# A change to a kernel

A Trainium2 kernel in raw Bass. Each change is traced through the code before it is run; then its result is given, and at the end why.

## The inputs

From the reference program:

~~~python
D_MODEL = 1024
BATCH = 1
SEQ = 1024
DEPTH = 2
GLA_HEADS = 4
GLA_DK = 32
GLA_DV = 64
GLA_RANK = 16
GLA_GATE_TEMP = 16.0
DIFF_HEADS = 4
DIFF_HD = 64
DIFF_DV = 2 * DIFF_HD
HGRN_HEADS = 4
HGRN_DK = 64
HGRN_DV = 64
CHUNK = 16
Q_BLOCK = 128
ROPE_THETA = 10000.0
EPS = 1e-6
F_FLOOR = 1e-30
GLA_W = GLA_HEADS * GLA_DV
DIFF_W = DIFF_HEADS * DIFF_DV
HGRN_W = HGRN_HEADS * HGRN_DV
MIX_W = GLA_W + DIFF_W + HGRN_W
IN_SIZES = (
    GLA_HEADS * GLA_DK, GLA_HEADS * GLA_DK, GLA_W, GLA_W, GLA_RANK, GLA_RANK,
    DIFF_HEADS * 2 * DIFF_HD, DIFF_HEADS * 2 * DIFF_HD, DIFF_W, DIFF_W,
    HGRN_HEADS * HGRN_DK, HGRN_HEADS * HGRN_DK, HGRN_HEADS * HGRN_DK, HGRN_W, HGRN_W,
)
IN_W = sum(IN_SIZES)
DEPTH_2 = 1
CHUNK_2 = 64
PLE_DIM = 256
D_MIX = D_MODEL
D_CONV = D_MIX // 2
D_LRU = D_MIX - D_CONV
CONV_HEADS = 8
LRU_HEADS = 8
LRU_HEAD_DIM = D_LRU // LRU_HEADS
CONV_WIDTH = 31
LRU_CONV_WIDTH = 4
LRU_C = 8.0
N_GROUPS = 4
EXPERTS_PER_GROUP = 8
TOP_K = 2
def setup_inputs(seed=0):
    out = dict(first_inputs(seed))
    for name, value in second_inputs(seed + 1).items():
        if name != "x":
            out[name + "_2"] = value
    return out
def setup_inputs(seed=0):
    import zlib
    import numpy as np
    out = dict(_drawn_inputs(seed))
    spreads = {}
    factors = {'conv_dw_b_2': 3.787,
     'conv_ln_g_2': 3.069,
     'conv_ln_b_2': 5.168,
     'lru_b_r_2': 46.23,
     'lru_b_i_2': 29.845,
     'b_group_2': 5.073,
     'b_expert_2': 5.536,
     'g_ple_2': 8.0,
     'g_ple_proj_2': 3.886}
    for name, (base, spread) in spreads.items():
        noise = np.random.default_rng([zlib.crc32(name.encode()), seed]).standard_normal(out[name].shape)
        drawn = base * np.exp(spread * noise) if base else spread * noise
        out[name] = __import__('jax').numpy.asarray(drawn.astype(out[name].dtype))
    for name, factor in factors.items():
        out[name] = (out[name] * factor).astype(out[name].dtype)
    return out
~~~

## The kernel

This version passes the check below. Parts that the changes do not touch are left out, as marked.

~~~python
from contextlib import ExitStack
import math
import numpy as np
import concourse.bass as bass
from concourse import mybir
F32 = mybir.dt.float32
I32 = mybir.dt.int32
U32 = mybir.dt.uint32
ALU = mybir.AluOpType
ACT = mybir.ActivationFunctionType
AX = mybir.AxisListType
P = 128
D = 1024
SEQ = 1024
DEPTH = 2
KT = D // P
TT = SEQ // P
HALF = 512
EPS = 1e-6
F_FLOOR = 1e-30
GLA_HEADS, GLA_DK, GLA_DV, GLA_RANK, GATE_TEMP = 4, 32, 64, 16, 16.0
DIFF_HEADS, DIFF_HD = 4, 64
# ... lines 23 to 28 left out
C_PRE, C_BA, C_GLAN, C_HGRNN, C_LB, C_FLAG, C_DN, C_N = 0, 8, 10, 11, 12, 16, 17, 18
R_POST, R_LQ, R_LINIT, R_N = 0, 1024, 1280, 1282
S_LQ, S_LINIT, S_N = 0, 256, 258
K_ID, K_H, K_COS, K_SIN, K_LM, K_NH, K_EPS, K_N = 0, 128, 256, 1280, 2304, 3200, 3201, 3202
# ... lines 33 to 36 left out
    def wait(self, eng, key):
        eng.wait_ge(self.sem, self.order[key])
    def all(self, eng):
        eng.wait_ge(self.sem, len(self.order))
class Chain:
    def __init__(self, eng, sem):
        self.eng, self.sem, self.n = eng, sem, 0
    def did(self, ins):
        self.n += 1
        ins.then_inc(self.sem, 1)
        return self.n
    def wait(self, n=None):
        self.eng.wait_ge(self.sem, self.n if n is None else n)
    def link(self, ins):
        self.did(ins)
        self.wait()
def rsqrt_of_mean(nc, chain, out, total, n, minus_half):
    chain.link(nc.gpsimd.tensor_scalar(out, total, 1.0 / n, EPS, ALU.mult, ALU.add))
    return nc.gpsimd.tensor_tensor(out, out, minus_half, ALU.pow)
# ... lines 56 to 58 left out
        last = nc.scalar.activation(to[32 * j:32 * j + 32], src[other:other + 32], ACT.Copy, scale=1.0 if j % 2 else -1.0)
    return last
def layer_front(nc, S, tag, x_tile, col, hT, K, wv_dram, rows, cols, vt, small, first_loads, params, roots):
    with ExitStack() as ctx:
        sb = lambda name, shape, dt=F32: ctx.enter_context(nc.sbuf_tensor(tag + name, shape, dt))
# ... lines 64 to 78 left out
        with nc.Block() as block:
# ... lines 80 to 129 left out
            def _(dve):
                if params:
                    dve.wait_ge(params[2], 48)
                for t in range(TT):
# ... lines 134 to 138 left out
                    root = (rstd if roots is None else roots)[:, t:t + 1]
# ... lines 140 to 191 left out
def gated_scans(nc, S, ctx, tag, l, w_in, wa2, wt, s_w, hT, vt, gt, qk, y_dram, K, cols):
# ... lines 193 to 206 left out
    banks = list(head)
# ... lines 208 to 211 left out
    sb = lambda name, shape, dt=F32: ctx.enter_context(nc.sbuf_tensor(tag + name, shape, dt))
# ... lines 213 to 217 left out
    G = sb("gs_G", [P, NU, 2, TT])
# ... lines 219 to 303 left out
    def tensor(pe):
# ... lines 305 to 335 left out
        def scores(u, v, g):
# ... lines 337 to 340 left out
            for i in range(4):
                at = (4 * f + i) * P
# ... lines 343 to 425 left out
    def norm_root(act, u, vt):
# ... lines 427 to 430 left out
        nc.scalar.activation(rt[:], slot("n", u, vt)[:].rearrange("p a n -> p (a n)"), ACT.Sqrt, scale=1.0 / GLA_DV,
                             bias=K[:, K_EPS:K_EPS + 1]).then_inc(n_root.sem, 1)
# ... lines 433 to 537 left out
        last = nc.vector.tensor_tensor(half(yo, f), half(yo, f), half(rt[:], f), ALU.mult)
        if f == 1:
            last.then_inc(y_done.sem, 1)
    def vector(dve):
        c = Chain(dve, s_chain)
        V = nc.vector
# ... lines 544 to 599 left out
        def states(u):
# ... lines 601 to 609 left out
            for i in range(TT - 1):
                for d in range(2):
                    n = i if d == 0 else TT - 1 - i
                    j, at = where(d, n)
# ... lines 614 to 635 left out
        def finish(u):
            for vt in range(units[u]["nv"]):
                m = fin.index((u, vt))
                o_sq.wait(dve, (u, vt))
                gain = cols[:, C_GLAN:C_GLAN + 1] if u == 0 else cols[:, C_HGRNN:C_HGRNN + 1]
                gno = (0, 2, 3)[u] + vt
                bank_read.wait(dve, (f"g{gno}", 1))
                if m:
                    dve.wait_ge(s_yo, 16 * m)
                V.scalar_tensor_tensor(yo, slot("o", u, vt)[:].rearrange("p a n -> p (a n)"), gain, gate[:, gno % 2],
                                       ALU.mult, ALU.mult).then_inc(o_used.sem, 1)
                if u + 1 < NU and vt == units[u]["nv"] - 1:
                    prepare(u + 1)
                if m < len(fin) - 1:
                    n_root.wait(dve, (u, vt))
                    c.link(V.reciprocal(rt[:], rt[:]))
                    o_used.wait(dve, (u, vt))
                    V.tensor_tensor(yo, yo, rt[:], ALU.mult).then_inc(y_done.sem, 1)
# ... lines 654 to 699 left out
    last = fin[-1]
# ... lines 701 to 710 left out
def layer_attend(nc, S, ctx, tag, scans, wqk_dram, w_out, x_tile, x_out, hT, vt, gt, qk01, small, y_dram, post_dram, K, roots):
    N = len(ATT_STEPS)
    turns = [(h, w, f) for h in range(2, 4) for w in range(2) for f in range(2)]
    sb = lambda name, shape, dt=F32: ctx.enter_context(nc.sbuf_tensor(tag + name, shape, dt))
# ... lines 715 to 737 left out
    s_s, s_m, s_e, s_w2, s_t2, s_wT, s_pv, s_y, s_yt, s_ye, s_c = (
# ... lines 739 to 758 left out
    with nc.Block() as block:
# ... lines 760 to 785 left out
        def _(pool):
# ... lines 787 to 791 left out
            for g in range(END + 1):
# ... lines 793 to 796 left out
                at = product_at(g)
# ... lines 798 to 899 left out
        def _(act):
# ... lines 901 to 912 left out
            def exponentials(g, c):
# ... lines 914 to 916 left out
                nc.scalar.activation(e[:, g % 2, c, :], ps_s[c], ACT.Exp,
                                     bias=st[:, g, c:c + 1], scale=DIFF_HD ** -0.5,
                                     accum_out=st[:, g, 2 + c:3 + c]).then_inc(s_e, 1)
            for g in range(END):
# ... lines 921 to 925 left out
                if 6 <= g < N + 6:
# ... lines 927 to 929 left out
                    if ha < 2:
                        to = y01[:, ha, ia * P:(ia + 1) * P]
                    else:
                        to = y23[:, ia % 2, ha - 2, :]
# ... lines 934 to 1026 left out
def bass_stack(nc, d, roots):
    x_all = nc.dram_tensor("x_layers", [DEPTH + 1, SEQ, D], F32, kind="Internal").ap()
    y_dram = nc.dram_tensor("mixed", [KT, P, SEQ], F32, kind="Internal").ap()
    with ExitStack() as ctx:
        sb = lambda name, shape, dt=F32: ctx.enter_context(nc.sbuf_tensor(name, shape, dt))
        K = sb("consts", [P, K_N])
# ... lines 1033 to 1046 left out
        for l in range(DEPTH):
            sems, tag = [], "uv"[l] + "_"
            def S(name):
                sems.append(nc.alloc_semaphore(name=tag + name))
                return sems[-1]
            with ExitStack() as lctx:
                sb = lambda name, shape, dt=F32: lctx.enter_context(nc.sbuf_tensor(tag + name, shape, dt))
                hT = sb("hT", [P, KT, SEQ])
# ... lines 1055 to 1079 left out
CT = D_CONV // P
CONV_W, LRU_W, LRU_C = 31, 4, 8.0
N_GROUPS, PER_GROUP = 4, 8
N_EXP = N_GROUPS * PER_GROUP
D_EXP = 512
FT = D_EXP // P
PLE = 256
# ... lines 1087 to 1092 left out
N_SLOTS = (N_PASS + N_OVER) * P
# ... lines 1094 to 1096 left out
ARENA = 20 * 2048
A_Y = CT * (CONV_W - 1 + SEQ) + CT * (LRU_W - 1 + SEQ)
A_X = A_Y + 2 * CT * SEQ
R2_FFN, R2_B, R2_PLE, R2_PROJ, R2_FIN, R2_N = 0, 1024, 1060, 2084, 3108, 4132
(K2_ONE, K2_MEAN, K2_TRI, K2_REV, K2_REVG, K2_E, K2_O, K2_TOK, K2_EPS, K2_REVC, K2_EC, K2_BASE, K2_CAP, K2_ERM, K2_I, K2_THR, K2_N) = (
    0, 128, 256, 384, 416, 420, 452, 468, 476, 477, 478, 479, 607, 735, 863, 991, 991 + N_SLOTS // P + 1)
def mixer(nc, S, arena, x_tile, w_dram, wr_dram, w_out_dram, hT, K, K2, cols, params, roots, zero, clear_extra):
# ... lines 1104 to 1115 left out
    with ExitStack() as ctx:
        sb = lambda name, shape, dt=F32: ctx.enter_context(nc.sbuf_tensor(name, shape, dt))
        taken = [0]
        def take(*shape):
            n = math.prod(shape)
            flat = arena[:, taken[0]:taken[0] + n]
            taken[0] += n
            if len(shape) == 1:
                return flat
            if len(shape) == 2:
                return flat.rearrange("p (a b) -> p a b", b=shape[1])
            return flat.rearrange("p (a b c) -> p a b c", b=shape[1], c=shape[2])
# ... lines 1128 to 1140 left out
        w_out = arena[:, 0:KT * D]
# ... lines 1142 to 1162 left out
        bank = lambda b: pp[use_no[b] % 4]
# ... lines 1164 to 1184 left out
        with nc.Block() as block:
# ... lines 1186 to 1211 left out
            def _(pool):
# ... lines 1213 to 1215 left out
                for tap in range(1, CONV_W):
# ... lines 1217 to 1219 left out
                    ins = nc.gpsimd.tensor_tensor(cb[:, j], cb[:, j], prod[:, tap % 3], ALU.add)
# ... lines 1221 to 1225 left out
            def _(pe):
                def turn(t):
                    normed(pe, t)
                    if t >= 2:
                        pe.wait_ge(h_ready, t - 1)
                    for k in range(KT):
                        last = nc.tensor.transpose(p_t[:, t % 2, k, :], xn[:, t % 4, k * P:(k + 1) * P], ident)
                    last.then_inc(x_turned, 1)
# ... lines 1234 to 1281 left out
            def _(act):
                def products(taps):
                    j = POOL_TILE
                    for tap in taps:
# ... lines 1286 to 1290 left out
                        to = prod[:, tap % 3] if tap else cb[:, j]
# ... lines 1292 to 1309 left out
                def conv_bias(j):
# ... lines 1311 to 1315 left out
                    nc.scalar.activation(cb[:, j], src, ACT.Identity,
                                         bias=cols[:, C2_CB + j:C2_CB + j + 1]).then_inc(c_ready.sem, 1)
                def short_bias(j):
                    lconv.wait(act, j)
                    nc.scalar.activation(xr[:, j], short_out(j), ACT.Identity,
                                         bias=cols[:, C2_LCB + j:C2_LCB + j + 1]).then_inc(xr_ready.sem, 1)
# ... lines 1322 to 1363 left out
                for j in tiles:
                    for w in range(2):
                        for f in range(2):
# ... lines 1367 to 1369 left out
                            nc.scalar.activation(half((ra, ia)[w][:, j], f), bank(b)[:], ACT.Sigmoid,
                                                 bias=cols[:, col:col + 1]).then_inc(gate_read.sem, 1)
                act.wait_ge(s_nl, 1)
                for j in tiles:
                    gate_read.wait(act, ("w", j, 0, 1))
                    nc.scalar.activation(th[:, j], ra[:, j], ACT.Tanh, scale=sp_[:, 3, j:j + 1]).then_inc(s_th, 1)
                for j in tiles:
                    act.wait_ge(s_th, j + 1)
                    nc.scalar.activation(ra[:, j], ra[:, j], ACT.Exp, scale=sp_[:, 5, j:j + 1]).then_inc(s_a, 1)
                for j in tiles:
                    nc.scalar.activation(th[:, j], th[:, j], ACT.Sqrt, scale=-1.0).then_inc(s_rt, 1)
                evacuate("l1")
                for j in tiles:
                    act.wait_ge(s_nrm, j + 1)
                    nc.scalar.activation(cb[:, j], cb[:, j], ACT.Silu, scale=cols[:, C2_LG + j:C2_LG + j + 1],
                                         bias=cols[:, C2_LB + j:C2_LB + j + 1]).then_inc(y_conv, 1)
# ... lines 1386 to 1388 left out
            def _(dve):
# ... lines 1390 to 1397 left out
                def conv(j, taps):
                    acc = conv_out[j]
                    for tap in taps:
                        src = ub[:, j, tap:tap + SEQ]
                        if tap:
                            c.wait(marks[j])
                            ins = nc.vector.scalar_tensor_tensor(acc, src, conv_col(tap, j), acc, ALU.mult, ALU.add)
# ... lines 1405 to 1411 left out
                def short_conv(j):
# ... lines 1413 to 1418 left out
                    for tap in range(LRU_W):
                        wcol = cols[:, C2_LW + tap * CT + j:C2_LW + tap * CT + j + 1]
                        src = xb[:, j, tap:tap + SEQ]
                        if tap:
                            c.wait()
                            ins = nc.vector.scalar_tensor_tensor(acc, src, wcol, acc, ALU.mult, ALU.add)
# ... lines 1425 to 1494 left out
                for j in tiles:
# ... lines 1496 to 1498 left out
                    c.link(nc.vector.scalar_tensor_tensor(i_, ra[:, j], 1.0, i_, ALU.add, ALU.mult))
                    dve.wait_ge(s_rt, j + 1)
                    c.link(nc.vector.tensor_tensor(i_, i_, th[:, j], ALU.mult))
                    c.link(nc.vector.tensor_tensor_scan(th[:, j], ra[:, j], i_, 0.0, ALU.mult, ALU.add))
# ... lines 1503 to 1505 left out
    return ap.rearrange("p (c k) -> p k c", k=parts)
class Programs:
# ... lines 1508 to 1514 stand in the diff
        taken = [0]
        def take(*shape):
            n = math.prod(shape)
            flat = space[:, taken[0]:taken[0] + n]
            assert taken[0] + n <= space.shape[1]
            taken[0] += n
            if len(shape) == 1:
                return flat
            if len(shape) == 2:
                return flat.rearrange("p (a b) -> p a b", b=shape[1])
            return flat.rearrange("p (a b c) -> p a b c", b=shape[1], c=shape[2])
        return take
# ... lines 1527 to 1533 stand in the diff
    hT = take(2, KT, P)
    ss = sb("nr_ss", [P, TT])
    rstd = sb("nr_r", [P, TT])
# ... lines 1537 to 1551 stand in the diff
    s_x, s_xo = [S(f"nr_x{i}") for i in range(NX)], [S(f"nr_xo{i}") for i in range(NX)]
    s_op, s_x3 = S("nr_op"), S("nr_x3")
    s_w, s_sq, s_rs, s_n, s_t, s_h, s_l, s_L, s_pc, s_c = (S("nr_w"), S("nr_sq"), S("nr_rs"), S("nr_n"), S("nr_t"),
        S("nr_h"), S("nr_l"), S("nr_L"), S("nr_pool"), S("nr_chain"))
    s_a, s_a2, s_M, s_cnt = S("nr_a"), S("nr_a2"), S("nr_M"), S("nr_cnt")
    G = lambda name, *shape: sb("nr_" + name, [P, *shape])
    gm, gs, oh4, em = G("gm", TT), G("gs", TT), G("oh4", TT, 4), take(TT, N_EXP)
# ... lines 1559 to 1565 left out
    E = slice(0, N_EXP)
    sl = G("sl", 2, TT)
    gx = G("gx", 4, TT)
# ... lines 1569 to 1574 stand in the diff
        def load_x(t):
# ... lines 1576 to 1582 stand in the diff
        sp.dma_start(wr[:], wr_dram).then_inc(s_w, 16)
        sp.dma_start(wp[:], w_ple).then_inc(s_wp, 16)
        for t in range(TT):
            sp.wait_ge(s_x3, t + 1)
            sp.dma_start(x3_dram[t * P:(t + 1) * P, :], xt[:, t % NX, :]).then_inc(s_xo[t % NX], 16)
            if t + NX < TT:
                sp.wait_ge(s_xo[t % NX], 16 * (t // NX + 1))
                sp.wait_ge(s_sq, t + 1)
                sp.wait_ge(s_n, t + 1)
# ... lines 1592 to 1598 stand in the diff
                act.wait_ge(s_sq, t)
            nc.scalar.activation(sq[:], xt[:, t % NX, :], ACT.Square, accum_out=ss[:, t:t + 1]).then_inc(s_sq, 1)
            act.wait_ge(s_et, t + 1)
            nc.scalar.activation(pT[:, t].rearrange("p k c -> p (k c)"), pl[1][:, 0:PLE], ACT.Copy).then_inc(s_ec, 1)
# ... lines 1603 to 1640 stand in the diff
        for k in range(KT):
            for f in range(2):
                last = nc.tensor.matmul(p_op[:, f * HALF:(f + 1) * HALF], y_of(k)[:, t * P:(t + 1) * P],
                                        w_out[:, k, f * HALF:(f + 1) * HALF], start=(k == 0), stop=(k == KT - 1))
        last.then_inc(s_op, 1)
    def turn(pe, t):
        pe.wait_ge(s_n, t + 1)
        if t:
            pe.wait_ge(s_h, t)
        for k in range(KT):
            last = nc.tensor.transpose(ps[:, k, :], xn[:, t % 2, k * P:(k + 1) * P], K[:, K_ID:K_ID + P])
        last.then_inc(s_t, 1)
    def embed_turn(pe, t):
        if t == 0:
            pe.wait_ge(s_pe, 16)
        else:
            pe.wait_ge(s_ec, t)
        for k in range(KP):
            last = nc.tensor.transpose(pl[1][:, k * P:(k + 1) * P], pt_[:, t, k * P:(k + 1) * P], K[:, K_ID:K_ID + P])
        last.then_inc(s_et, 1)
    def embed(pe, t):
        if t == 0:
            pe.wait_ge(s_wp, 16)
        if t >= 2:
            pe.wait_ge(s_esc, t - 1)
        pe.wait_ge(s_ec, t + 1)
        for k in range(KP):
            for f in range(2):
# ... lines 1669 to 1682 stand in the diff
            product(pe, t)
            if t:
                turn(pe, t - 1)
# ... lines 1686 to 1697 stand in the diff
        nc.tensor.matmul(pt[:, 1, 0:TT * N_EXP], K2[:, K2_ONE:K2_ONE + P], flat, start=True, stop=True)
        for t in range(TT):
            last = nc.tensor.matmul(pl[0][E, 0:1], M[:, t, :], K2[:, K2_ONE:K2_ONE + 1], start=(t == 0), stop=(t == TT - 1))
        last.then_inc(s_cnt, 1)
        embed(pe, 2)
        pe.wait_ge(s_cmp, 1)
        nc.tensor.matmul(pl[0][:, 64:64 + N_EXP], K2[E, K2_ONE:K2_ONE + P], cmpT[E, :], start=True, stop=True)
        nc.tensor.matmul(pl[1][E, 0:1], cmpT[E, :], K2[E, K2_ONE:K2_ONE + 1], start=True, stop=True).then_inc(s_rank, 1)
        pe.wait_ge(s_oh, 2)
        nc.tensor.matmul(pl[0][:, 0:N_EXP], K2[E, K2_BASE:K2_BASE + P], ohT[E, :], start=True, stop=True)
        nc.tensor.matmul(pl[0][:, 64:64 + N_EXP], K2[E, K2_CAP:K2_CAP + P], ohT[E, :], start=True, stop=True)
        nc.tensor.matmul(pl[0][:, 128:128 + N_EXP], K2[E, K2_ERM:K2_ERM + P], ohE[E, :], start=True, stop=True).then_inc(s_tab, 1)
# ... lines 1710 to 1727 stand in the diff
            dve.wait_ge(s_l, t - 1)
# ... lines 1729 to 1735 stand in the diff
            nc.vector.tensor_tensor(xt[:, t % NX, :], p_op[:], xt[:, t % NX, :], ALU.add).then_inc(s_x3, 1)
            if t:
                turned(dve, t - 1)
# ... lines 1739 to 1743 left out
            nc.vector.scalar_tensor_tensor(xn[:, t % 2, :].rearrange("p (k c) -> p k c", c=P), by_part(xt[:, t % NX, :], KT),
                                           rstd[:, t:t + 1], by_part(gain, KT), ALU.mult, ALU.mult).then_inc(s_n, 1)
# ... lines 1746 to 1750 left out
        dve.wait_ge(s_L, TT)
        V = nc.vector
# ... lines 1753 to 1775 left out
        V.tensor_tensor(M[:], oh[:, 0], oh[:, 1], ALU.add).then_inc(s_M, 1)
# ... lines 1777 to 1788 left out
        V.tensor_scalar(ohT[E, :], pl[0][E, 64:64 + N_EXP], K2[E, K2_EC:K2_EC + 1], None, ALU.is_equal).then_inc(s_oh, 1)
# ... lines 1790 to 1792 left out
        V.tensor_copy(R["order"], pl[0][:, 128:128 + N_EXP]).then_inc(R["ordered"], 1)
# ... lines 1794 to 1822 left out
        V.tensor_tensor(in_row[:], wide(at[:], P), down(K2[:, K2_I:K2_I + P], P), ALU.is_equal).then_inc(s_lists, 1)
# ... lines 1824 to 1830 left out
        V.tensor_copy(idx[:], pl[1][:, 0:NB]).then_inc(s_idx, 1)
# ... lines 1832 to 1851 left out
class Ahead:
    PLACE, TILES, WEIGHT_AT, ROWS_AT = 2048, 2, 14, 12
    def __init__(self, S, arena, x_dram, w_gate, rows_dram):
        at = lambda place, n: arena[:, place * self.PLACE:place * self.PLACE + n]
# ... lines 1856 to 1858 left out
        self.s_w, self.s_x, self.s_rows = [S("fn_w0"), S("fn_w1")], [S(f"fn_x{i}") for i in range(self.TILES)], S("fn_rows")
        self.x_dram, self.w_gate, self.rows_dram = x_dram, w_gate, rows_dram
    def load(self, sp, place_free):
# ... lines 1862 to 1866 left out
        for t in range(self.TILES):
            sp.dma_start(self.xt[t], self.x_dram[t * P:(t + 1) * P, :]).then_inc(self.s_x[t], 16)
        place_free(self.ROWS_AT + 1)
        for to, at in ((self.ple_gain, R2_PLE), (self.final_gain, R2_FIN)):
            sp.dma_start(to, self.rows_dram[:, at:at + D].broadcast_to([P, D])).then_inc(self.s_rows, 16)
def experts(nc, S, arena, w1, w3, w2, hf_dram, y_slots, R, idx, K, K2, y_of, w_out, ahead, routing):
    NR = 20
# ... lines 1874 to 1879 left out
    at = {key: i for i, key in enumerate(loads)}
    with ExitStack() as ctx:
        sb = lambda name, shape, dt=F32: ctx.enter_context(nc.sbuf_tensor(name, shape, dt))
        PLACE = KT * D_EXP // 2
        ring = arena[:, 0:NR * PLACE].rearrange("p (a n) -> p a n", n=PLACE)
# ... lines 1885 to 1892 left out
        p_1 = ctx.enter_context(nc.psum_tensor("ex_p1", [P, D_EXP], F32))
# ... lines 1894 to 1896 left out
        p_y = ctx.enter_context(nc.psum_tensor("ex_py", [P, D], F32))
        s_ring = [S(f"ex_w{i}") for i in range(NR)]
        s_g, s_o = [S("ex_g0"), S("ex_g1")], [S("ex_o0"), S("ex_o1")]
# ... lines 1900 to 1907 stand in the diff
        w13 = lambda n, j, k: ring[:, place(n, j, k // 4), k % 4 * D_EXP:(k % 4 + 1) * D_EXP]
        w2_ = lambda n, k, f: ring[:, place(n, 2, k // 2), k % 2 * D + f * HALF:k % 2 * D + (f + 1) * HALF]
        with nc.Block() as block:
            @block.sync
            def _(sp):
                route.sync(sp)
                sp.wait_ge(R["ordered"], 1)
                ids = {}
                for i, (n, j, p) in enumerate(loads):
                    if n not in ids:
                        r = RANK_ORDER[n]
                        ids[n] = sp.value_load(R["order"][0:1, r:r + 1], min_val=0, max_val=N_EXP - 1)
                    if i == FREE:
# ... lines 1921 to 1926 stand in the diff
                        if was == 2:
                            sp.wait_ge(y_part, 2 * last_pass[m] + before + 1)
                        else:
                            sp.wait_ge(h_part, 4 * last_pass[m] + 2 * was + before + 1)
                    part = slice(p * PLACE, (p + 1) * PLACE)
                    sp.dma_start(ring[:, i % NR, :], (w1, w3, w2)[j](ids[n])[:, part]).then_inc(s_ring[i % NR], 16)
# ... lines 1933 to 1938 left out
                ahead.load(sp, lambda p: place_free(max(i for i in range(len(loads)) if i % NR == p)))
            @block.gpsimd
            def _(pool):
                def gather(b):
                    if b == 0:
                        pool.wait_ge(s_idx, 1)
                        for t in range(2):
                            pool.wait_ge(s_st[t], 16 * TT // 2)
                    if b >= 2:
                        pool.wait_ge(x_turned, b - 1)
                    nc.gpsimd.indirect_dma_start(xe[:, b % 2, :], None, hf_dram,
                                                 bass.IndirectOffsetOnAxis(ap=idx[:, b:b + 1], axis=0)).then_inc(s_g[b % 2], 16)
# ... lines 1951 to 1954 left out
            def _(pe):
                def arrived(n, j, p):
                    i = at[n, j, p]
                    pe.wait_ge(s_ring[i % NR], 16 * (i // NR + 1))
# ... lines 1959 to 2000 left out
                route.tensor(pe)
                turn_x(0)
                for b in range(N_PASS):
# ... lines 2004 to 2008 left out
                    else:
                        route.embedded(pe)
# ... lines 2011 to 2013 left out
            def _(act):
                def copy_x(b):
                    act.wait_ge(x_turned, b + 1)
# ... lines 2017 to 2024 stand in the diff
                        act.wait_ge(h_mul, b)
                    nc.scalar.activation(sil[:], p_1[:], ACT.Silu).then_inc(h_act, 1)
                    if b + 1 < N_PASS:
                        copy_x(b + 1)
# ... lines 2029 to 2031 left out
                    nc.scalar.activation(hidT[:, b % 2], p_t, ACT.Copy).then_inc(h_read, 1)
                    if b:
                        act.wait_ge(y_read, b)
                        act.dma_start(y_slots(b - 1), ye[:, (b - 1) % 2]).then_inc(s_o[(b - 1) % 2], 16)
                act.wait_ge(y_read, N_PASS)
                act.dma_start(y_slots(N_PASS - 1), ye[:, (N_PASS - 1) % 2]).then_inc(s_o[(N_PASS - 1) % 2], 16)
# ... lines 2038 to 2056 left out
def extra_blocks(nc, S, arena, sems, w1, w3, w2, hf_dram, y_slots, idx, K, over):
    with ExitStack() as ctx:
        sb = lambda name, shape, dt=F32: ctx.enter_context(nc.sbuf_tensor(name, shape, dt))
        taken = [0]
        def take(n, inner=None):
            flat = arena[:, taken[0]:taken[0] + n]
            taken[0] += n
            return flat.rearrange("p (k n) -> p k n", n=inner) if inner else flat
# ... lines 2065 to 2079 left out
        s_i, s_t, s_r, s_h, s_a, s_m, s_y, s_e, s_o = (S("xb_i"), S("xb_t"), S("xb_r"), S("xb_h"),
# ... lines 2081 to 2084 left out
        with nc.If(n_over > 0):
            with nc.Fori(0, N_OVER) as o:
                with nc.If(n_over > o):
                    with nc.Block() as block:
                        @block.sync
                        def _(sp):
# ... lines 2091 to 2094 left out
                            sp.wait_ge(s_e, 1)
                            sp.dma_start(y_slots(o + N_PASS), ye[:]).then_inc(s_o, 16)
# ... lines 2097 to 2126 left out
                        def _(act):
                            act.wait_ge(s_t, 1)
                            nc.scalar.activation(xT[:], p_x[:], ACT.Copy).then_inc(s_r, 1)
# ... lines 2130 to 2132 left out
                            nc.scalar.activation(hidT[:], p_t[:], ACT.Copy).then_inc(s_r, 1)
                        @block.vector
                        def _(dve):
# ... lines 2136 to 2139 left out
                            dve.wait_ge(s_y, 1)
                            nc.vector.tensor_copy(ye[:], p_y[:]).then_inc(s_e, 1)
                    nc.all_engine_barrier()
# ... lines 2143 to 2149 stand in the diff
        taken = [0]
        def take(*shape):
            n = math.prod(shape)
            flat = arena[:, taken[0]:taken[0] + n]
            taken[0] += n
            if len(shape) == 1:
                return flat
            if len(shape) == 2:
                return flat.rearrange("p (a b) -> p a b", b=shape[1])
            return flat.rearrange("p (a b c) -> p a b c", b=shape[1], c=shape[2])
        wg, xt, em = ahead.wg, ahead.xt + [take(D) for _ in range(NB - 2)], take(NB, D)
        y = take(NB, 2, D)
# ... lines 2162 to 2167 stand in the diff
        p_g = [ctx.enter_context(nc.psum_tensor(f"fn_pg{i}", [P, D], F32)) for i in range(2)]
        s_w = ahead.s_w
        two = lambda n: [S(f"fn_{n}0"), S(f"fn_{n}1")]
        s_x, s_o = ahead.s_x + [S(f"fn_x{i}") for i in range(2, NB)], two("o")
        s_y = [ctx.enter_context(nc.semaphore(f"fn_y{i}")) for i in range(NB)]
        s_e = [S(f"fn_e{i}") for i in range(NB)]
# ... lines 2174 to 2178 left out
        with nc.Block() as block:
            @block.sync
            def _(sp):
                def load(t):
                    if t >= NB:
                        sp.wait_ge(s_f, t - NB + 1)
                    if t >= len(ahead.xt):
                        sp.dma_start(xt[t % NB], x_dram[t * P:(t + 1) * P, :]).then_inc(s_x[t % NB], 16)
                    sp.dma_start(em[:, t % NB], em_dram[t * P:(t + 1) * P, :]).then_inc(s_e[t % NB], 16)
                for t in range(TT):
# ... lines 2189 to 2194 stand in the diff
                def gather(t):
                    if t >= NB:
                        pool.wait_ge(s_ad, t - NB + 1)
                    for n in range(2):
                        nc.gpsimd.indirect_dma_start(y[:, t % NB, n, :], None, y_dram, bass.IndirectOffsetOnAxis(
                            ap=R["slots"][:, n, t:t + 1], axis=0)).then_inc(s_y[t % NB], 16)
                for t in range(NB):
                    gather(t)
                for n, t in norms:
                    squared.wait(pool, (n, t))
                    rsqrt_of_mean(nc, c, rs[:, n, t:t + 1], ss[:, n, t:t + 1], D, K[:, P:P + 1]).then_inc(s_rs, 1)
                    if n == 0 and t + NB < TT:
                        gather(t + NB)
            @block.tensor
            def _(pe):
                def turn(t):
                    pe.wait_ge(s_n, t + 1)
                    if t >= 2:
                        pe.wait_ge(s_r, t - 1)
                    for k in range(KT):
                        last = nc.tensor.transpose(p_t[t % 2][:, k, :], xn[:, t % 2, k * P:(k + 1) * P], ident)
                    last.then_inc(s_t, 1)
# ... lines 2217 to 2231 left out
            def _(act):
# ... lines 2233 to 2239 left out
                def turned(t):
# ... lines 2241 to 2243 left out
                    nc.scalar.activation(xT[:, t % 2], p_t[t % 2][:], ACT.Copy).then_inc(s_r, 1)
# ... lines 2245 to 2248 left out
                for t in range(TT):
# ... lines 2250 to 2260 left out
                    act.dma_start(out_dram[t * P:(t + 1) * P, :], fo[:, t % 2]).then_inc(s_o[t % 2], 16)
# ... lines 2262 to 2264 left out
            def _(dve):
                c = Chain(dve, s_c)
                V = nc.vector
                def front(t):
                    x = xt[t % NB]
                    dve.wait_ge(s_x[t % NB], 16 * (t // NB + 1))
                    dve.wait_ge(s_y[t % NB], 32 * (t // NB + 1))
                    c.link(V.scalar_tensor_tensor(x, y[:, t % NB, 0], R["gates"][:, 0, t:t + 1], x, ALU.mult, ALU.add))
                    V.scalar_tensor_tensor(x, y[:, t % NB, 1], R["gates"][:, 1, t:t + 1], x, ALU.mult, ALU.add).then_inc(s_ad, 1)
# ... lines 2274 to 2277 left out
                    V.scalar_tensor_tensor(xn[:, t % 2], x, rs[:, 0, t:t + 1], ahead.ple_gain,
                                           ALU.mult, ALU.mult).then_inc(s_n, 1)
                dve.wait_ge(ahead.s_rows, 32)
                front(0)
                front(1)
                for t in range(TT):
                    if t + 2 < TT:
# ... lines 2285 to 2290 stand in the diff
                    dve.wait_ge(s_x5, t + 1)
                    root_ready.wait(dve, (1, t))
                    if t >= 2:
                        dve.wait_ge(s_o[t % 2], 16 * (t // 2))
                    V.scalar_tensor_tensor(fo[:, t % 2], x, rs[:, 1, t:t + 1], ahead.final_gain,
                                           ALU.mult, ALU.mult).then_inc(s_f, 1)
def second_block(nc, d, x_dram, roots, out):
    hf = nc.dram_tensor("hf", [SEQ, D], F32, kind="Internal").ap()
    x3 = nc.dram_tensor("x_mixed", [SEQ, D], F32, kind="Internal").ap()
    y_slots = nc.dram_tensor("slot_results", [N_SLOTS, D], F32, kind="Internal").ap()
    em_dram = nc.dram_tensor("ple_embed", [SEQ, D], F32, kind="Internal").ap()
    tile_of = lambda ap: (lambda t: ap[t * P:(t + 1) * P, :])
    with ExitStack() as ctx:
        sems = []
        def S(name):
            s = ctx.enter_context(nc.semaphore(name))
            sems.append(s)
            return s
        sb = lambda c, name, shape, dt=F32: c.enter_context(nc.sbuf_tensor(name, shape, dt))
        K2 = sb(ctx, "consts2", [P, K2_N])
# ... lines 2311 to 2317 stand in the diff
        slot_rows = y_slots.rearrange("(b p) n -> b p n", p=P)
        def clear_extra(sp, sem):
            sp.dma_start(slot_rows[N_PASS:].rearrange("b p n -> p b n"),
                         zero[:].unsqueeze(1).broadcast_to([P, N_OVER, D])).then_inc(sem, 16)
        actx = ExitStack()
        arena = sb(actx, "arena", [P, ARENA])
# ... lines 2324 to 2327 left out
        with ExitStack() as m:
            hT = sb(m, "hT2", [P, KT, SEQ])
            w = d["w_in_2"]
            mixer(nc, S_early, arena, tile_of(x_dram), lambda off: w[:, off:off + P].rearrange("(k p) n -> p k n", p=P), d["wri"],
                  d["w_out_2"].rearrange("(k p) n -> p k n", p=P), hT, K, K2, cols, d, roots, zero, clear_extra)
# ... lines 2333 to 2335 left out
        y_of = lambda k: arena[:, A_Y + k * SEQ:A_Y + (k + 1) * SEQ]
        w_out = arena[:, 0:KT * D].rearrange("p (k n) -> p k n", n=D)
# ... lines 2338 to 2341 left out
        slots = lambda b: slot_rows[bass.ds(b, 1)].rearrange("o p n -> p (o n)")
        ahead = Ahead(S, arena, x3, d["w_gate"].rearrange("(k p) n -> p k n", p=P), d["rows2"])
        experts(nc, S, arena, w1, w3, w2, hf, slots, R, idx, K, K2, y_of, w_out, ahead,
# ... lines 2345 to 2351 stand in the diff
        x_all = bass_stack(nc, d, roots)
        second_block(nc, d, x_all[DEPTH], roots[:, DEPTH - 1], out.rearrange("b s d -> (b s) d"))
def constants():
# ... lines 2355 to 2358 left out
    c[:, K_EPS] = EPS
# ... lines 2360 to 2427 left out
    given.update(w_in_2=one["w_in"], w_out_2=one["w_out"], w1=one["w1"], w3=one["w3"], w2=one["w2"], w_ple=one["w_ple"],
                 w_gate=one["w_ple_gate"], p_2=one["p"][0])
# ... lines 2430 to 2436 left out
~~~

## The check

Each version is built for the chip and then run in the instruction-level simulator with its race detector on. The run must end, and the outputs must be finite and agree with the reference within bounds. A version can fail by a data race, a semaphore race, a deadlock, NaN or inf, wrong values, a read of memory that it has not written, or a refusal by the build. The simulator fills memory that was never written with NaN and refuses most reads of bytes that still belong to an earlier tile. The race detector takes semaphore waits and drains, with what follows from them, as order. Queue order serves between TensorE's matmuls and transposes, except in the row-tile case below; on another engine it does not order a compute instruction's write after an earlier compute instruction's read, whatever the distance. It also counts as data races, when nothing orders them, two engines on one PSUM bank and 32-partition quadrant, reads included; two matmuls from different row tiles of one tiling mode into one bank and quadrant; and two Pool instructions in which different Q7 cores both read or both write the same 16 partitions, the cores being counted from each operand's start partition. A wait on an engine's compute instruction covers its earlier compute instructions. Most reads of SBUF or PSUM bytes last written under another tensor's name are refused, padding included.

## Change 1, to the kernel above

~~~diff
--- before.py
+++ after.py
@@ -1508,7 +1508,7 @@
     def __init__(self, sync, gpsimd, tensor, scalar, vector, embedded, embeds_stored):
         self.sync, self.gpsimd, self.tensor, self.scalar, self.vector = sync, gpsimd, tensor, scalar, vector
         self.embedded, self.embeds_stored = embedded, embeds_stored
-def project_route(nc, S, ctx, first_half, second_half, y_of, w_out, in_row, banks, x_tile, x3_dram, hf_dram, wr_dram, p_dram, w_ple, em_dram,
+def project_route(nc, S, ctx, first_half, second_half, embed_space, y_of, w_out, in_row, banks, x_tile, x3_dram, hf_dram, wr_dram, p_dram, w_ple, em_dram,
                   rows_dram, K, K2, R, idx, s_st, s_idx):
     sb = lambda name, shape, dt=F32: ctx.enter_context(nc.sbuf_tensor(name, shape, dt))
     def taker(space):
@@ -1527,7 +1527,7 @@
     NX = 3
     xt = taker(first_half)(NX, D)
     take = taker(second_half)
-    gain, bias, proj_gain = take(D), take(N_GROUPS + N_EXP), take(D)
+    gain, bias = take(D), take(N_GROUPS + N_EXP)
     s_rows = S("nr_rows")
     sq = take(D)
     xn = take(2, D)
@@ -1537,15 +1537,9 @@
     wr = sb("nr_w", [P, KT, N_GROUPS + N_EXP])
     L = sb("nr_L", [P, TT, N_GROUPS + N_EXP])
     KP = PLE // P
-    wp = take(KP, D)
-    pt_ = take(TT, PLE)
-    pT = take(TT, KP, P)
-    em_ = take(2, D)
-    sqe = take(D)
     sse = sb("nr_sse", [P, TT])
-    rse = sb("nr_rse", [P, TT])
-    s_pe, s_wp, s_et, s_ec, s_e, s_esq, s_ers, s_esc, s_em = (S("nr_pe"), S("nr_wp"), S("nr_et"), S("nr_ec"), S("nr_e"),
-        S("nr_esq"), S("nr_ers"), S("nr_esc"), S("nr_em"))
+    s_pe, s_wp, s_et, s_ec, s_e, s_esq, s_esc = (S("nr_pe"), S("nr_wp"), S("nr_et"), S("nr_ec"), S("nr_e"),
+        S("nr_esq"), S("nr_esc"))
     s_eo = [S("nr_eo0"), S("nr_eo1")]
     p_op, ps, pl, pt = banks
     p_e = lambda t: pt[:].rearrange("p a n -> p (a n)") if t == TT - 1 else ps[:].rearrange("p k c -> p (k c)") if t % 2 else p_op[:]
@@ -1569,6 +1563,9 @@
     NB, NK = N_SLOTS // P, 2 * TT
     past, in_block, which, at = take(NK, NB + 1), take(NK, NB), G("which", NK), G("at", NK)
     s_lists, s_listed = S("nr_lists"), S("nr_listed")
+    take = taker(embed_space)
+    wp, pt_, pT = take(KP, D), take(TT, PLE), take(TT, KP, P)
+    em_, sqe = take(2, D), take(D)
     spread = lambda ap, n: ap.unsqueeze(2).broadcast_to([P, TT, n])
     across = lambda ap, n: ap.unsqueeze(1).broadcast_to([P, TT, n])
     def sync(sp):
@@ -1576,7 +1573,7 @@
             sp.dma_start(xt[:, t % NX, :], x_tile(t)).then_inc(s_x[t % NX], 16)
         load_x(0)
         load_x(1)
-        for to, at in ((gain, R2_FFN), (bias, R2_B), (proj_gain, R2_PROJ)):
+        for to, at in ((gain, R2_FFN), (bias, R2_B)):
             sp.dma_start(to, rows_dram[:, at:at + to.shape[1]].broadcast_to([P, to.shape[1]])).then_inc(s_rows, 16)
         load_x(2)
         sp.dma_start(pt_[:], p_dram.rearrange("(t p) n -> p t n", p=P)).then_inc(s_pe, 16)
@@ -1592,7 +1589,7 @@
                 load_x(t + NX)
         for j in range(NX):
             sp.wait_ge(s_xo[j], 16 * len(range(j, TT, NX)))
-    def scalar(act):
+    def scalar(act, first_copy):
         for t in range(TT):
             act.wait_ge(s_x3, t + 1)
             if t:
@@ -1603,38 +1600,38 @@
             act.wait_ge(s_n, t + 1)
             act.dma_start(hf_dram[t * P:(t + 1) * P, :], xn[:, t % 2, :]).then_inc(s_st[t % 2], 16)
         def embed_store(t):
-            act.wait_ge(s_em, t + 1)
+            act.wait_ge(s_esc, t + 1)
             act.dma_start(em_dram[t * P:(t + 1) * P, :], em_[:, t % 2, :]).then_inc(s_eo[t % 2], 16)
-        for t in range(TT):
+        def embed_out(t):
             act.wait_ge(s_e, t + 1)
             if t:
                 act.wait_ge(s_esq, t)
             nc.scalar.activation(sqe[:], p_e(t), ACT.Square, accum_out=sse[:, t:t + 1]).then_inc(s_esq, 1)
-            act.wait_ge(s_ers, t + 1)
             if t >= 2:
                 act.wait_ge(s_eo[t % 2], 16 * (t // 2))
-            nc.scalar.activation(em_[:, t % 2, :], p_e(t), ACT.Copy, scale=rse[:, t:t + 1]).then_inc(s_esc, 1)
-            if t:
-                embed_store(t - 1)
+            nc.scalar.activation(em_[:, t % 2, :], p_e(t), ACT.Copy).then_inc(s_esc, 1)
+            embed_store(t)
+        for t in range(TT - 1):
+            embed_out(t)
             if t == 2:
                 act.wait_ge(s_a, 2)
                 nc.scalar.activation(tmp4[:], tmp4[:], ACT.Exp)
                 nc.scalar.activation(gx[:, 0, :], gx[:, 0, :], ACT.Exp).then_inc(s_a2, 1)
-        embed_store(TT - 1)
+        first_copy(act)
+        embed_out(TT - 1)
     def gpsimd(pool, gather):
         c = Chain(pool, s_pc)
         for t in range(TT):
             pool.wait_ge(s_sq, t + 1)
             rsqrt_of_mean(nc, c, rstd[:, t:t + 1], ss[:, t:t + 1], D, K[:, P:P + 1]).then_inc(s_rs, 1)
+        gather(0)
+        gather(1)
+        pool.wait_ge(s_esq, TT)
+        c.link(nc.gpsimd.tensor_scalar(R["embed_roots"], sse[:], 1.0 / D, EPS, ALU.mult, ALU.add))
         for t in range(TT):
-            pool.wait_ge(s_esq, t + 1)
-            rsqrt_of_mean(nc, c, rse[:, t:t + 1], sse[:, t:t + 1], D, K[:, P:P + 1]).then_inc(s_ers, 1)
-            pool.wait_ge(s_esc, t + 1)
-            nc.gpsimd.tensor_tensor(em_[:, t % 2, :], em_[:, t % 2, :], proj_gain, ALU.mult).then_inc(s_em, 1)
-            if t == GATHER_AT:
-                gather(0)
-                gather(1)
-    GATHER_AT = 5
+            root = R["embed_roots"][:, t:t + 1]
+            c.did(nc.gpsimd.tensor_tensor(root, root, K[:, P:P + 1], ALU.pow))
+        c.wait()
     def product(pe, t):
         if t:
             pe.wait_ge(s_x3, t)
@@ -1669,14 +1666,16 @@
                 last = nc.tensor.matmul(p_e(t)[:, f * HALF:(f + 1) * HALF], pT[:, t, k, :],
                                         wp[:, k, f * HALF:(f + 1) * HALF], start=(k == 0), stop=(k == KP - 1))
         last.then_inc(s_e, 1)
+    def logit_at(t):
+        return pl[0][:, 64 * (t % 2):64 * (t % 2) + N_GROUPS + N_EXP]
     def logits(pe, t):
         if t == 0:
             pe.wait_ge(s_w, 16)
         pe.wait_ge(s_h, t + 1)
-        if t:
-            pe.wait_ge(s_L, t)
+        if t >= 2:
+            pe.wait_ge(s_L, t - 1)
         for k in range(KT):
-            last = nc.tensor.matmul(pl[0][:, 0:36], hT[:, t % 2, k, :], wr[:, k, :], start=(k == 0), stop=(k == KT - 1))
+            last = nc.tensor.matmul(logit_at(t), hT[:, t % 2, k, :], wr[:, k, :], start=(k == 0), stop=(k == KT - 1))
         last.then_inc(s_l, 1)
     def tensor(pe):
         for t in range(TT):
@@ -1686,12 +1685,13 @@
             embed_turn(pe, t)
             if t >= 2:
                 logits(pe, t - 2)
-        turn(pe, TT - 1)
         logits(pe, TT - 2)
-        logits(pe, TT - 1)
         pe.wait_ge(s_x3, TT)
         embed(pe, 0)
+        turn(pe, TT - 1)
+        logits(pe, TT - 1)
         embed(pe, 1)
+        pe.wait_ge(s_L, TT)
         pe.wait_ge(s_M, 1)
         flat = M[:].rearrange("p t e -> p (t e)")
         nc.tensor.matmul(pt[:, 0, 0:TT * N_EXP], K2[:, K2_TRI:K2_TRI + P], flat, start=True, stop=True)
@@ -1710,18 +1710,18 @@
         embed(pe, 3)
         embed(pe, 4)
         embed(pe, 5)
+        embed(pe, 6)
         pe.wait_ge(s_lists, 1)
         for m in range(NK):
             last = nc.tensor.matmul(pl[1][:, 0:NB], in_row[:, m, :], in_block[:, m, :], start=(m == 0), stop=(m == NK - 1))
         last.then_inc(s_listed, 1)
-        embed(pe, 6)
         embed(pe, 7)
         pe.wait_ge(s_esc, 6)
     def embedded(pe):
         pe.wait_ge(s_esc, TT)
     def add_bias(dve, t):
         dve.wait_ge(s_l, t + 1)
-        nc.vector.tensor_tensor(L[:, t, :], pl[0][:, 0:36], bias, ALU.add).then_inc(s_L, 1)
+        nc.vector.tensor_tensor(L[:, t, :], logit_at(t), bias, ALU.add).then_inc(s_L, 1)
     def turned(dve, t):
         dve.wait_ge(s_t, t + 1)
         if t >= 2:
@@ -1729,7 +1729,7 @@
         nc.vector.tensor_copy(hT[:, t % 2], ps[:]).then_inc(s_h, 1)
     def vector(dve):
         c = Chain(dve, s_c)
-        dve.wait_ge(s_rows, 48)
+        dve.wait_ge(s_rows, 32)
         for t in range(TT):
             dve.wait_ge(s_op, t + 1)
             dve.wait_ge(s_x[t % NX], 16 * (t // NX + 1))
@@ -1900,8 +1900,9 @@
         x_turned, x_read, h_part, h_act, h_mul, h_turned, h_read, y_part, y_read = (
             S("ex_xt"), S("ex_xr"), S("ex_hd"), S("ex_ha"), S("ex_hm"), S("ex_ht"), S("ex_hr"), S("ex_yd"), S("ex_yr"))
         ident = K[:, K_ID:K_ID + P]
-        FREE = NR // 2
-        route = project_route(nc, S, ctx, arena[:, A_X:FREE * PLACE], arena[:, FREE * PLACE:NR * PLACE], y_of, w_out,
+        FREE, EMBED = NR // 2, 3 * NR // 4
+        route = project_route(nc, S, ctx, arena[:, A_X:FREE * PLACE], arena[:, FREE * PLACE:EMBED * PLACE],
+                              arena[:, EMBED * PLACE:NR * PLACE], y_of, w_out,
                               ye[:].rearrange("p a n -> p (a n)").rearrange("p (m c) -> p m c", c=P),
                               (p_y, p_x, [p_1, p_3], pair), *routing, K, K2, R, idx, s_st, s_idx)
         place = lambda n, j, p: at[n, j, p] % NR
@@ -1921,6 +1922,8 @@
                         sp.wait_ge(s_idx, 1)
                         for t in range(2):
                             sp.wait_ge(s_st[t], 16 * TT // 2)
+                    if i == EMBED:
+                        for t in range(2):
                             sp.wait_ge(route.embeds_stored[t], 16 * TT // 2)
                     if i >= NR:
                         m, was, before = loads[i - NR]
@@ -2017,8 +2020,7 @@
                     if b >= 2:
                         act.wait_ge(h_part, 4 * (b - 1))
                     nc.scalar.activation(xT[:, b % 2], p_x[:], ACT.Copy).then_inc(x_read, 1)
-                route.scalar(act)
-                copy_x(0)
+                route.scalar(act, lambda act: copy_x(0))
                 for b in range(N_PASS):
                     act.wait_ge(h_part, 4 * (b + 1))
                     if b:
@@ -2143,7 +2145,7 @@
                     for s in sems[first_sem:]:
                         nc.gpsimd.sem_clear(s)
                     nc.all_engine_barrier()
-def finish(nc, S, arena, ahead, x_dram, em_dram, y_dram, out_dram, R, K):
+def finish(nc, S, arena, ahead, x_dram, em_dram, y_dram, out_dram, rows_dram, R, K):
     NB = 4
     with ExitStack() as ctx:
         sb = lambda name, shape, dt=F32: ctx.enter_context(nc.sbuf_tensor(name, shape, dt))
@@ -2162,6 +2164,8 @@
         xn = take(2, D)
         xT = take(2, KT, P)
         sg, fo, sq = take(2, D), take(2, D), take(D)
+        proj_gain, s_pg = take(D), S("fn_pg")
+        assert taken[0] <= ahead.ROWS_AT * ahead.PLACE
         ss = sb("fn_ss", [P, 2, TT])
         rs = sb("fn_rs", [P, 2, TT])
         p_t = [ctx.enter_context(nc.psum_tensor(f"fn_pt{i}", [P, KT, P], F32)) for i in range(2)]
@@ -2189,6 +2193,8 @@
                     if t < 2:
                         sp.wait_ge(s_y[t], 32)
                     load(t)
+                    if t == 1:
+                        sp.dma_start(proj_gain, rows_dram[:, R2_PROJ:R2_PROJ + D].broadcast_to([P, D])).then_inc(s_pg, 16)
             @block.gpsimd
             def _(pool):
                 c = Chain(pool, s_pc)
@@ -2285,6 +2291,10 @@
                         front(t + 2)
                     x = xt[t % NB]
                     dve.wait_ge(s_e[t % NB], 16 * (t // NB + 1))
+                    if t == 0:
+                        dve.wait_ge(s_pg, 16)
+                    c.link(V.scalar_tensor_tensor(em[:, t % NB], em[:, t % NB], R["embed_roots"][:, t:t + 1], proj_gain,
+                                                  ALU.mult, ALU.mult))
                     dve.wait_ge(s_sg, t + 1)
                     c.link(V.tensor_tensor(sg[:, t % 2], em[:, t % NB], sg[:, t % 2], ALU.mult))
                     V.tensor_tensor(x, x, sg[:, t % 2], ALU.add).then_inc(s_x5, 1)
@@ -2311,7 +2321,7 @@
         K = sb(ctx, "consts_b", [P, P + 1])
         R = {"slots": sb(ctx, "slots", [P, 2, TT], I32)[:], "gates": sb(ctx, "gates", [P, 2, TT])[:],
              "over": sb(ctx, "over", [P, 1 + N_OVER], I32)[:], "order": sb(ctx, "order", [P, N_EXP], I32)[:],
-             "ordered": S("expert_order")}
+             "embed_roots": sb(ctx, "embed_roots", [P, TT])[:], "ordered": S("expert_order")}
         idx = sb(ctx, "slot_idx", [P, N_SLOTS // P], I32)
         cols = sb(ctx, "cols2", [P, C2_N])
         zero = sb(ctx, "zero_row", [P, D])
@@ -2345,7 +2355,7 @@
                 (tile_of(x_dram), x3, hf, d["w_route"].rearrange("(p k) n -> p k n", p=P), d["p_2"],
                  d["w_ple"].rearrange("(k p) n -> p k n", p=P), em_dram, d["rows2"]))
         extra_blocks(nc, S, arena, sems, w1, w3, w2, hf, slots, idx, K, R["over"])
-        finish(nc, S, arena, ahead, x3, em_dram, y_slots, out, R, K)
+        finish(nc, S, arena, ahead, x3, em_dram, y_slots, out, d["rows2"], R, K)
         actx.close()
 def program(nc, d, out):
     with nc.sbuf_tensor("next_roots", [P, DEPTH, TT], F32) as roots:
~~~

### Trace

1. The hunks.
- `project_route` gains `embed_space`; `proj_gain` leaves it.
- `wp`, `pt_`, `pT`, `em_`, `sqe` move to `embed_space`; `rse`, `s_ers`, `s_em` go.
- Row loads drop from three to two on `s_rows`.
- `scalar` gains `first_copy`; `embed_out` copies unscaled and stores on `s_esc`.
- `gpsimd` runs both gathers, then computes `R["embed_roots"]` for all tiles.
- `logit_at(t)` alternates columns 0:36 and 64:100 of `pl[0]`; the wait in `logits` becomes `s_L >= t - 1` for `t >= 2`.
- The PE tail is reordered, `pe.wait_ge(s_L, TT)` is added, `embed(pe, 6)` moves before the `s_lists` wait.
- `add_bias` reads `logit_at(t)`; `s_rows` wait goes 48 to 32.
- `experts` splits the arena at `FREE` and `EMBED`; the `embeds_stored` wait moves to `i == EMBED`; `copy_x(0)` is passed in.
- `finish` loads `proj_gain` on `s_pg` and scales `em` on VectorE.
- `R` gains `embed_roots`, shape [128, 8].

2. Arena layout. `PLACE = 8*512//2 = 2048`, `FREE = 10`, `EMBED = 15`. `embed_space` holds 5 × 2048 = 10240 elements. The takes are `wp` 2×1024, `pt_` 8×256, `pT` 8×2×128, `em_` 2×1024, each 2048, and `sqe` 1024: 9216 ≤ 10240. `second_half` shrinks from 20480 to 10240. Printed takes: `gain` 1024, `bias` 36, `sq` 1024, `xn` 2048, `hT` 2048, `em` 256, total 6436. That leaves 3804 for `past`, `in_block` (16 × (2·NB + 1)) and any takes in lines 1559 to 1565, which are left out, as are `N_PASS` and `N_OVER`. The total cannot be formed.

3. Which bank is `logit_at(t)`? `pl` is `[p_1, p_3]`, and `p_1` is `psum_tensor("ex_p1", [P, D_EXP], F32)`: 512 fp32, 2 KiB per partition, the size of one bank. Columns 0:36 are bytes 0 to 143, columns 64:100 are bytes 256 to 399 of that row. The matmul's stationary operand `hT[:, t % 2, k, :]` has 128 columns, so the output covers 128 partitions, all four quadrants. `add_bias` reads all 128 partitions too. The two places have disjoint bytes but share bank and quadrants.

4. What ordered the two engines before? The old wait was `if t: pe.wait_ge(s_L, t)`. `s_L` rises once per `add_bias`, so `logits(t)` started only after `add_bias(t-1)` had finished reading `pl[0]`. The new wait is `if t >= 2: pe.wait_ge(s_L, t - 1)`, which covers `add_bias(t-2)` only. The question: does another wait put `add_bias(t-1)` before `logits(t)`?

5. First trips on TensorE. Loop trip `tt` runs `product(tt)`, `turn(tt-1)`, `embed_turn(tt)`, `logits(tt-2)`. `logits(0)` comes at trip 2 and gives `s_l = 1`. `logits(1)` comes at trip 3, with no `s_L` wait. The VectorE-raised waits before it are `s_x3 >= 3` in `product(3)`, `s_n >= 3` and `s_h >= 2` in `turn(2)`, and `s_h >= 2` in `logits(1)`. `s_n >= 3` is the `scalar_tensor_tensor` at the end of VectorE trip 2, and it covers everything VectorE issued earlier. Whether `add_bias(0)` stands before it depends on the call site of `add_bias`, in lines 1739 to 1743 or 1746 to 1750, which are left out. The loop trips alone therefore do not decide.

6. The old code bounds that call site. `add_bias(j)` waits `s_l >= j + 1`, so it follows `logits(j)`. In the old tail the order was `turn(7)`, `logits(6)`, `logits(7)`. `turn(7)` waits `s_n >= 8` and `logits(6)` came after it on the queue. Hence `add_bias(6)`, which needs `logits(6)`, stood after the instruction raising `s_n` to 8, or the passing kernel would have hung. It also cannot be covered by `s_x3 >= 8`, which is earlier still on VectorE.

7. Last trips in the new tail: `logits(6)`, `s_x3 >= 8`, `embed(0)`, `turn(7)`, `logits(7)`. `logits(7)` waits `s_h >= 8` and `s_L >= 6`; the second covers `add_bias(5)`. `s_h >= 8` is the copy in `turned(dve, 7)`, which waits `s_t >= 8`. `add_bias(6)` lies after the `s_n = 8` instruction, either before or after `turned(7)`. If `add_bias(6)` follows `turned(7)`, no wait of `logits(7)` covers it: `logits(7)` writes columns 64:100 while VectorE reads columns 0:36. If it precedes `turned(7)`, `s_h >= 8` covers it. The old order `turn(7)`, `logits(6)` permits both, so step 6 bounds the site without fixing it. The printed loop shows `turned(dve, t - 1)` directly after the `s_x3` add and before the left-out lines 1739 to 1743. The wait `dve.wait_ge(s_l, t - 1)` inside `turned(t)` puts `logits(t-2)` before `turned(t)`, and nothing more.

8. Both patterns tested on a middle trip. Suppose `add_bias(j)` is called in VectorE trip `j + a`. `logits(j+1)` runs at PE trip `j + 3`, after `s_n >= j + 3`, the end of VectorE trip `j + 2`. It is covered only for `a <= 2` with the call before the `s_n` instruction. `logits(j)` runs at PE trip `j + 2`, after `turn(j+1)` waits `s_n >= j + 2`, so `a >= 2`. For `a = 2` the loop is ordered. The tail then has `add_bias(5)` in trip 7, and `add_bias(6)`, `add_bias(7)`, `turned(7)` after the loop. For `a = 3` every loop trip is unordered. The printed lines show the wait in `logits` aimed at this bank weakened by one, with no printed line restoring it.

9. What a collision counts as. The Trainium skill, "PSUM — Partial Sum Buffer", states that two engines on one bank and quadrant collide even at disjoint columns, and advises guarding by bank × quadrant, not by address. The check counts such a pair as a data race. Alternating columns inside `p_1` gives no protection.

10. Later users of `pl[0]`: the count matmul into `pl[0][E, 0:1]` follows the new `pe.wait_ge(s_L, TT)`, which covers `add_bias(7)`.

11. Reordered `embed(0)` and `embed(1)`. `p_e(0)` is `p_op`, last read by the add covered by `s_x3 >= 8`. `p_e(1)` is `ps`, last read by `turned(7)`, covered by `s_h >= 8` in `logits(7)` just before. Both readers are finished.

12. `first_copy` against `embed(7)`. ScalarE runs `embed_out(0..6)`, `copy_x(0)`, `embed_out(7)`. `copy_x(0)` waits `x_turned >= 1` from `turn_x(0)`, after `route.tensor`. That function ends on `s_esc >= 6`, met before `copy_x(0)`; `embed(7)` needs `s_esc >= 6` as well. No cycle there. But `turn_x(0)` writes `p_x`, which is `ps`, used by `p_e(5)`: `s_esc >= 6` covers that copy. `embed(6)` before `s_lists` needs `s_esc >= 5`, reachable once `s_a >= 2` is met.

13. `em_` slots. `embed_out(t)` waits `s_eo[t % 2] >= 16 * (t // 2)` before overwriting and `s_esc >= t + 1` before the store. Ring places 15 to 19 are loaded after `embeds_stored >= 64` on both, which follows all embed reads and the Squares earlier on ScalarE.

14. Pool roots. `s_esq >= 8` precedes the read of `sse`; `c.link` orders the `pow` instructions after it; each touches its own column from partition 0. `finish` reads the roots in a later block. `s_pg >= 16` precedes the first read of `proj_gain`, and `s_rows >= 32` matches two loads. The assert sum: 2048 + 4096 + 8192 + 2048 + 2048 + 5120 + 1024 = 24576 = 12 × 2048, which holds with equality. The value `em × root × proj_gain` equals the old product.

15. Weighing. The arithmetic, counts and printed space sums hold. The weakened `s_L` wait lets TensorE write `p_1` with no printed order against `add_bias(t-1)` reading the same bank, most plainly `logits(7)` against `add_bias(6)`. Only an unprinted call order could cover it. A build refusal from the `second_half` assert would come earlier but has no printed support. The forecast is a PSUM bank conflict.

Verdict before the run: it fails with a data race (chance of passing: 30 in 100).

### Result

The version failed with a data race.

~~~text
PsumBankConflict: PSUM bank conflict (core 0): PE WRITE(ex_p1) and the earlier DVE READ(ex_p1) both use PSUM bank 2, partitions 0-31, and nothing orders them: the earlier instruction is DVE instruction #1608 and engine PE is only synchronized with DVE instructions through #1607.
Prior Instruction I-17517 : DVE TensorTensor wait:S[nr_l]>=1 out=[dt.float32@nr_L_set:[[288, 128], [1, 36]]] in=[dt.float32@ex_p1_set:[[512, 128], [1, 36]], dt.float32@arena_set+21504:[[40960, 128], [1, 36]]] op=AluOpType.add  update:S[nr_L]++1
Current Instruction I-14849 :  PE Matmult wait:S[nr_h]>=2 out=[dt.float32@ex_p1_set+64:[[512, 128], [1, 36]]] in=[dt.float32@nr_w_set:[[288, 128], [1, 36]], dt.float32@arena_set+25636:[[40960, 128], [1, 128]]] start_tensor_calc=True stop_tensor_calc=False tile_size=(128, 128) tile_position=(0, 0) 
~~~

## Trying a fix

Step 4 found this fault. The message's write at `ex_p1`+64, waiting `nr_h`>=2, is `logits(1)`; its read, #1608 waiting `nr_l`>=1, is `add_bias(0)`; PE is synchronized only through #1607. `logits(t)` must again wait for `s_L` to reach t, since both column places share bank 2.

~~~diff
--- before.py
+++ after.py
@@ -1673,6 +1673,6 @@
             pe.wait_ge(s_w, 16)
         pe.wait_ge(s_h, t + 1)
-        if t >= 2:
-            pe.wait_ge(s_L, t - 1)
+        if t:
+            pe.wait_ge(s_L, t)
         for k in range(KT):
             last = nc.tensor.matmul(logit_at(t), hT[:, t % 2, k, :], wr[:, k, :], start=(k == 0), stop=(k == KT - 1))
~~~

`logits(t)` now follows `add_bias(t-1)` for every t from 1 to 7, whichever columns are used. The new tail keeps `turn(pe, TT - 1)` before `logits(pe, TT - 1)`, so waiting for `s_L` = 7 blocks neither possible place of `add_bias(6)`, and no cycle appears. No space or semaphore is added. The remaining risk is a fault hidden behind the first, in left-out users of the split arena or in the new embedding and gather order. Chance of passing: 82 in 100.

The patched version passed the check.

The run confirms that waiting for `s_L` to reach t orders the pair, for the simulator only, as the patched version was not run on a chip. The patch cures the fault and leaves the rest of the change in place. It gives up the overlap of `logits(t)` with `add_bias(t-1)`, so the alternating columns of `logit_at` now serve nothing. Keeping the overlap would take a second bank for odd tiles.

## Why change 1 failed

Two engines on one PSUM bank and quadrant need an order between them even at disjoint columns. The rule stands in the check, and the Trainium skill, "PSUM — Partial Sum Buffer", agrees. Before the change, `if t: pe.wait_ge(s_L, t)` held each `logits(t)` until the previous tile's bias add had read the bank.

A chip would be harmed where the two overlap: the page reports error 1004 and wrong data for the reader (not run).

The trace in hindsight. Steps 3, 4 and 9 decided it and hold. Steps 5 to 8 rested on the left-out call site of `add_bias`; the message settles it, since the read of tile 0 is already unordered.

Step 15 ranks "most plainly `logits(7)` against `add_bias(6)`"; the pair met first is six tiles earlier.

Step 8 is false in "For `a = 2` the loop is ordered": by its own condition that needs the call before the `s_n` instruction. PE had waited `s_n >= 3`, the read is the next VectorE instruction after those it covers, and trip 3 opens with the `s_x3` add; so `add_bias(0)` stands in trip 2 after the `s_n` instruction. That instruction is therefore not the end of its trip, as steps 5 and 8 call it. Step 8's "so `a >= 2`" also overlooks `a = 1` with the call after the `s_n` instruction, which would not hang.

Step 2's unformed `second_half` total fits: the build accepted it. The patched version passed with the new tail order, the split arena and the later Pool roots in place, so no second fault lay behind the first in this check.

To carry over. When a wait on a PSUM reader is relaxed because the output now alternates between two places, compute the bank and the quadrants of each place: two column ranges of one [128, 512] fp32 tensor that fills a bank share that bank, and where they also share a quadrant the two engines still need an order between them.
